# A change to a kernel

A Trainium2 kernel in raw Bass. Each change is traced through the code before it is run; then its result is given, and at the end why.

## The inputs

From the reference program:

~~~python
D_MODEL = 1024
BATCH = 1
SEQ = 2048
DEPTH = 1
GRID_W = 64
CTX_LEN = 256
D_HG = 512
HG_HEADS = 4
HG_DK = D_HG // HG_HEADS
HG_DV = HG_DK
HG_CHUNK = 64
D_RW = D_MODEL - D_HG
RW_HEAD = 64
RW_HEADS = D_RW // RW_HEAD
RW_DECAY_LORA = 32
RW_AAA_LORA = 32
RW_GATE_LORA = 96
HG_COLS = 5 * D_HG
RW_COLS = 3 * D_RW + 2 * RW_DECAY_LORA + RW_AAA_LORA + RW_GATE_LORA
D_IN = HG_COLS + RW_COLS
N_GROUPS = 8
EXPERTS_PER_GROUP = 8
N_EXPERTS = N_GROUPS * EXPERTS_PER_GROUP
TOP_K_INNER = 2
D_EXPERT = 512
MOE_BLOCK = 128
N_MOD = 6
DN_ALPHA = (2.0 * DEPTH) ** 0.25
DN_BETA = (8.0 * DEPTH) ** -0.25
LN_EPS = 1e-5
HEAD_NORM_EPS = 1e-6
RW_GN_EPS = 64e-5
RW_DECAY_SCALE = math.exp(-0.5)
kernel_name = "hybrid_hgrn2_rwkv7_hmoe_dit_block"
~~~

The reference program's inputs, by name, type and shape:

~~~text
x: float32 [1, 2048, 1024]
c: float32 [1, 1024]
ctx: float32 [1, 256, 1024]
c_ctx: float32 [1024]
w_mod: float32 [1, 1024, 6144]
b_mod: float32 [1, 6144]
w_in: float32 [1, 1024, 4288]
w_out: float32 [1, 1024, 1024]
hg_lb_logits: float32 [2, 2, 512]
hg_norm_w: float32 [1, 512]
rw_mu: float32 [1, 1728]
rw_w0: float32 [1, 2, 512]
rw_w_decay2: float32 [1, 2, 32, 512]
rw_a0: float32 [1, 512]
rw_w_a2: float32 [1, 32, 512]
rw_w_g2: float32 [1, 96, 512]
rw_k_k: float32 [1, 512]
rw_k_a: float32 [1, 512]
rw_r_k: float32 [1, 8, 64]
rw_gn_w: float32 [1, 512]
rw_gn_b: float32 [1, 512]
ln1_g: float32 [1, 1024]
ln1_b: float32 [1, 1024]
ln2_g: float32 [1, 1024]
ln2_b: float32 [1, 1024]
moe_w_group: float32 [1, 1024, 8]
moe_b_group: float32 [1, 8]
moe_w_router: float32 [1, 1024, 64]
moe_b_router: float32 [1, 8, 8]
moe_w_gate: float32 [1, 64, 1024, 512]
moe_w_up: float32 [1, 64, 1024, 512]
moe_w_down: float32 [1, 64, 512, 1024]
~~~

## The kernel

This version passes the check below. Parts that the changes do not touch are left out, as marked.

~~~python
import itertools
import math
from contextlib import ExitStack
import concourse.bass as bass
from concourse import mybir
F32 = mybir.dt.float32
I32 = mybir.dt.int32
U32 = mybir.dt.uint32
ALU = mybir.AluOpType
ACT = mybir.ActivationFunctionType
AX = mybir.AxisListType
P = 128
D = 1024
KD = D // P
# ... lines 15 to 17 left out
GROUP = 256
NG = (CTX + LAT) // GROUP
D_HG = 512
HH = 4
# ... lines 22 to 24 left out
LORA = 32
# ... lines 26 to 28 left out
RW_C = 64
RW_STEPS = (CTX + LAT) // RW_C
N_EXP = 64
N_GRP = 8
# ... lines 33 to 44 left out
class Order:
    def __init__(self, eng, sem):
        self.eng, self.sem, self.per, self.g, self.k = eng, sem, 0, 0, 0
# ... lines 48 to 50 left out
    def link(self, ins):
        self.count(ins)
        self.eng.wait_ge(self.sem, self.g * self.per + self.k)
    def repeat(self, first, count, body):
# ... lines 55 to 57 left out
        self.per = self.k
        if count > 1:
            with self.eng.Fori(1, count) as g:
# ... lines 61 to 63 left out
def peel(eng, count, body):
    body(0)
    if count > 1:
        with eng.Fori(1, count) as g:
            body(g)
class Mem:
# ... lines 70 to 72 left out
    def sb(self, name, shape, dt=F32):
        return self.ctx.enter_context(self.nc.sbuf_tensor(f"{self.stage}_{name}", shape, dt))
    def ps(self, name, shape, dt=F32):
        return self.ctx.enter_context(self.nc.psum_tensor(f"{self.stage}_{name}", shape, dt))
# ... lines 77 to 82 left out
def modulation(nc, A, S, K):
    with ExitStack() as ctx:
# ... lines 85 to 89 left out
        row = m.sb("row", [P, 3, 512])
        lbl = m.sb("lb_logits", [P, 2, 2, HH])
        lmax = m.sb("lb_max", [P, 2, HH])
        lexp = m.sb("lb_exp", [P, 2, 2, HH])
        lsum = m.sb("lb_sum", [P, 2, HH])
        zeros = m.sb("zeros", [P, 14 * GRID_W])
        acc = [m.ps(f"acc{j}", [P, 512]) for j in range(3)]
# ... lines 97 to 101 left out
        po, l_sem = m.sem("pool_order"), m.sem("spare_rows_set")
        spare = m.sb("spare_rows", [P, LIST_ROWS // P, 3], I32)
        with nc.Block() as block:
# ... lines 105 to 130 left out
            def _(pool):
# ... lines 132 to 138 left out
                nc.gpsimd.memset(K["ident"][:], 0.0).then_inc(po, 1)
                pool.wait_ge(po, 1)
                nc.gpsimd.affine_select(out=K["ident"][:], in_=K["ident"][:], compare_op=ALU.not_equal, fill=1.0,
# ... lines 142 to 149 left out
            def _(dve):
# ... lines 151 to 163 left out
                for b in range(3):
                    dve.wait_ge(k_sem, b + 1)
                    for j in range(4):
                        q = slice(32 * j, 32 * j + 2)
                        nc.vector.tensor_tensor(row[q, b, :], acc[b][q, :], row[q, b, :], ALU.add).then_inc(ev_sem, 1)
            @block.tensor
            def _(pe):
                pe.wait_ge(silu_sem, 1)
                for b in range(3):
                    pe.wait_ge(w_sem[b], 16 * KD)
                    for k in range(KD):
                        for j in range(4):
                            c0 = b * 2 * D + j * 512
                            mm = nc.tensor.matmul(acc[b][32 * j:32 * j + 2, :], cs[:, k, :], w[:, k, c0:c0 + 512],
                                                  start=(k == 0), stop=(k == 7))
                    mm.then_inc(k_sem, 1)
def wait(eng, sem, value):
    if not isinstance(value, int) or value > 0:
        eng.wait_ge(sem, value)
def masks(nc, A, S, K):
    with ExitStack() as ctx:
# ... lines 185 to 192 left out
        with nc.Block() as block:
# ... lines 194 to 199 left out
            def _(dve):
# ... lines 201 to 211 left out
                nc.vector.tensor_copy(K["row"][:], si[:, 0:1])
# ... lines 213 to 218 left out
                for l in range(7):
                    o.link(nc.vector.tensor_tensor(xf[:], ge[:, l, :], ge[:, l + 1, :], ALU.subtract))
                    for d in range(2):
                        o.link(nc.vector.tensor_tensor(K["lvl"][:, d, l, :], xf[:], order[:, d, :], ALU.mult))
                o.link(nc.vector.tensor_scalar(xf[:], ge[:, 6, :], -1.0, 1.0, ALU.mult, ALU.add))
                for d in range(2):
                    o.link(nc.vector.tensor_tensor(K["before"][:, d, :], xf[:], order[:, d, :], ALU.mult))
                    o.link(nc.vector.tensor_tensor(K["upto"][:, d, :], K["before"][:, d, :], K["ident"][:], ALU.add))
                for h in range(2):
                    q = slice(h * RW_C, (h + 1) * RW_C)
                    nc.vector.tensor_copy(K["idc"][q, :], K["ident"][q, q])
                    for d in range(2):
                        nc.vector.tensor_copy(K["lvc"][q, d], K["lvl"][q, d, 0:6, q])
                        nc.vector.tensor_copy(K["bu"][q, d, 0, :], K["before"][q, d, q])
                        nc.vector.tensor_copy(K["bu"][q, d, 1, :], K["upto"][q, d, q])
                nc.vector.memset(K["first"][:, 0, :, 0:1], 0.0)
                nc.vector.memset(K["first"][:, 1, :, P - 1:P], 0.0)
                o.link(nc.vector.memset(K["eps"][:], 1e-19))
HG_TASKS = 16
# ... lines 238 to 243 stand in the diff
    lo, hi = v[:, :, 0:half], v[:, :, half:2 * half]
    if d == 0:
        return v, lo, hi, v[:, :, half - 1:half]
    return v, hi, lo, v[:, :, half:half + 1]
class HgrnScan:
    def __init__(self, nc, m, S, K):
        self.nc, self.S, self.K = nc, S, K
        sb, ps, sem = m.sb, m.ps, m.sem
        self.qkf = [[sb(f"qkf{u}{d}", [P, 3, HH, P]) for d in range(2)] for u in range(2)]
        self.v = [[sb(f"v{u}{d}", [P, D_HG]) for d in range(2)] for u in range(2)]
        self.lf = [sb(f"logf{d}", [P, HH, P]) for d in range(2)]
# ... lines 255 to 268 stand in the diff
                 "k_turned k_copied out_done out_copied stored0 stored1 state_done state_updated order_dve state_zero inputs_used turns")
        self.s = {n: sem(n) for n in names.split()}
    def sync(self, sp, n, u):
        s, S = self.s, self.S
        for d in range(2):
            wait(sp, s["inputs_used"], 2 * (n - 2) + d + 1)
            sp.dma_start(self.qkf[u][d][:], S["hg_in"][d, bass.ds(n, 1)].rearrange("n x p h t -> p (n x) h t")).then_inc(s[f"loaded{u}{d}"], 16)
            sp.dma_start(self.v[u][d][:], S["hg_v"][d, bass.ds(n, 1)].rearrange("n p e -> p (n e)")).then_inc(s[f"loaded{u}{d}"], 16)
    def act(self, act, n, u):
        nc, s, K = self.nc, self.s, self.K
        for d in range(2):
# ... lines 280 to 282 left out
            nc.scalar.activation(self.lf[d][:], self.qkf[u][d][:, 2], ACT.Ln, bias=K["eps"][:, 0:1]).then_inc(s["logf"], 1)
        for d in range(2):
# ... lines 285 to 291 left out
            for h in range(HH):
# ... lines 293 to 306 left out
        for d in range(2):
            yield HG_OUT + 0.05 * d + 0.02
            act.wait_ge(s["out_done"], 2 * n + d + 1)
            wait(act, s[f"stored{d}"], 16 * n)
            nc.scalar.activation(self.ob[d][:], self.po[:], ACT.Copy).then_inc(s["out_copied"], 1)
            act.wait_ge(s["out_copied"], 2 * n + d + 1)
            act.dma_start(self.S["hg_o"][d, bass.ds(n, 1)].rearrange("n p (h e) -> p (n h) e", h=HH), self.ob[d][:]).then_inc(s[f"stored{d}"], 16)
    def pool(self, pool, n, u):
        nc, s = self.nc, self.s
        for d in range(2):
            yield HG_ENDS + 0.04 + 0.015 * d
            pool.wait_ge(s["ends_ready"], 2 * n + d + 1)
            nc.gpsimd.tensor_tensor(self.ekb[d][:], self.qkf[u][d][:, 1], self.ekb[d][:], ALU.mult).then_inc(s["k_scaled"], 1)
            wait(pool, s["out_done"], 2 * (n - 1) + d + 1)
            nc.gpsimd.tensor_tensor(self.eb[d][:], self.qkf[u][d][:, 0], self.eb[d][:], ALU.mult).then_inc(s["q_scaled"], 1)
        for t in range(2, HG_TASKS):
# ... lines 323 to 326 left out
            q, k = self.qkf[u][d][:, 0], self.qkf[u][d][:, 1]
# ... lines 328 to 330 left out
            nc.gpsimd.tensor_tensor(zq, level_views(q, d, l)[2], dq, ALU.mult).then_inc(s["z_ready"], 1)
    def pe(self, pe, n, u):
        nc, s = self.nc, self.s
        for t in range(HG_TASKS):
            yield hg_time(t)
            d, r = t % 2, t % 4
# ... lines 337 to 348 stand in the diff
                pe.wait_ge(s["k_scaled"], 2 * n + dd + 1)
                if dd == 0:
                    wait(pe, s["state_updated"], 2 * n)
                else:
                    pe.wait_ge(s["k_copied"], 2 * n + 1)
                for h in range(HH):
                    mm = nc.tensor.transpose(self.pst[:, h, :], self.ekb[dd][:, h, :], self.K["ident"][:])
                mm.then_inc(s["k_turned"], 1)
        for d in range(2):
            yield HG_OUT + 0.05 * d
# ... lines 359 to 370 stand in the diff
            for h in range(HH):
                mm = nc.tensor.matmul(self.pst[:, h, :], self.khT[d][:, h, :], self.v[u][d][:, h * P:(h + 1) * P], start=True, stop=True)
            mm.then_inc(s["state_done"], 1)
    def dve(self, dve, n, u):
        nc, s, K = self.nc, self.s, self.K
        flat = lambda t: t.rearrange("p h t -> p (h t)")
        def difference(t):
# ... lines 378 to 380 left out
                dve.wait_ge(s["summed"], 2 * n + d + 1)
            v, _, _, _ = level_views(self.diff[r][:], d, l)
            bv, _, _, ref = level_views(self.b[d][:], d, l)
            nc.vector.tensor_tensor(v, bv, ref.broadcast_to(bv.shape), ALU.subtract).then_inc(s["diff_ready"], 1)
        def combine_scores(t):
            d = t % 2
            dve.wait_ge(s["scored"], 16 * n + t + 1)
# ... lines 388 to 399 stand in the diff
            wait(dve, s["exp_ready"], 14 * n)
            rev = (lambda a: a) if d == 0 else (lambda a: a[:, ::-1])
            nc.vector.tensor_tensor_scan(rev(flat(self.b[d][:])), rev(flat(K["first"][:, d])), rev(flat(self.lf[d][:])),
                                         0.0, ALU.mult, ALU.add).then_inc(s["summed"], 1)
        order = sorted([(hg_time(t) - 0.12, 0, t) for t in range(2, HG_TASKS)] + [(hg_time(t) + 0.03, 1, t) for t in range(HG_TASKS)])
        for time, kind, t in order:
            yield time
            (difference, combine_scores)[kind](t)
        for d in range(2):
# ... lines 409 to 412 left out
            for h in range(HH):
# ... lines 414 to 416 left out
            if d == 1:
                dve.wait_ge(s["out_done"], 2 * n + 2)
                dve.wait_ge(s["state_updated"], 2 * n + 2)
                nc.vector.memset(K["spare"][:, 0:1], 0.0).then_inc(s["inputs_used"], 2)
def rw_projection(nc, A, S, K):
    with ExitStack() as ctx:
# ... lines 423 to 431 left out
        tp = [m.ps(f"turned{j}", [P, 512]) for j in range(4)]
        mp = [m.ps(f"product{j}", [P, 512]) for j in range(2)]
# ... lines 434 to 440 left out
        with nc.Block() as block:
# ... lines 442 to 579 left out
            def _(pe):
                def turn(g, b):
                    for u in range(2):
# ... lines 583 to 586 left out
                        for k in range(KD):
                            t = nc.tensor.transpose(tp[2 * u + k // 4][:, (k % 4) * P:(k % 4 + 1) * P],
                                                    x[b][:, u, k * P:(k + 1) * P], K["ident"][:])
                            if k % 4 == 3:
                                t.then_inc(s["turned"], 1)
                def products(g, b):
                    pe.wait_ge(s["hT_ready_act"], 8 * g + 8)
                    pe.wait_ge(s["hT_ready_dve"], 8 * g + 8)
                    for o, (c0, width) in enumerate(outs):
# ... lines 596 to 599 left out
                        for k in range(KD):
                            mm = nc.tensor.matmul(mp[o % 2][0:width, 0:GROUP], w_in[:, k, c0 - 5 * D_HG:c0 - 5 * D_HG + width], hT[b][:, k, :],
                                                  start=(k == 0), stop=(k == KD - 1))
                        mm.then_inc(s["product_done"], 1)
# ... lines 604 to 615 left out
HG_OUTS = ([("q", h, h * P) for h in range(HH)] + [("z", h, 2 * D_HG + h * P) for h in range(HH)]
           + [("i", u, D_HG) for u in range(2)] + [("z", 4 + h, 3 * D_HG + h * P) for h in range(HH)] + [("g", u, 4 * D_HG) for u in range(2)])
def out_time(o):
    return 0.01 + 0.98 * sum(2 if HG_OUTS[j][0] in "ig" else 1 for j in range(o)) / 16
class HgProjection:
    def __init__(self, nc, m, S, K):
        self.nc, self.S, self.K = nc, S, K
        self.w, self.hT = K["w_hg"], [m.sb(f"hT{b}", [P, KD, GROUP]) for b in range(2)]
        self.sig, self.sigg = m.sb("sig", [P, 2, 2, GROUP]), m.sb("sig_gate", [P, D_HG])
        self.qo, self.ko, self.fo = (m.sb(f"{x}_out", [P, HH, GROUP]) for x in "qkf")
        self.io, self.go = m.sb("i_out", [P, 2, D_HG]), m.sb("g_out", [P, 2, D_HG])
        self.mp = [m.ps(f"product{j}", [P, 512]) for j in range(4)]
# ... lines 628 to 634 left out
            sp.sem_inc(self.K["turns"], 1)
# ... lines 636 to 662 left out
        for n, per in (("q_stored", 4), ("z_stored", 8), ("i_stored", 4), ("g_stored", 2)):
            pool.wait_ge(self.s[n], 16 * per * NG)
    def act(self, act, g, b):
        nc, s, sig = self.nc, self.s, self.sig
        nth = 0
        for o, (kind, j, _) in enumerate(HG_OUTS):
# ... lines 669 to 676 left out
            elif kind == "z":
# ... lines 678 to 682 left out
    def dve(self, dve, g, b):
        nc, s, K, sig = self.nc, self.s, self.K, self.sig
        first = isinstance(g, int) and g == 0
        nth = 0
        for o, (kind, j, _) in enumerate(HG_OUTS):
# ... lines 688 to 696 left out
            elif kind == "z":
# ... lines 698 to 704 left out
            elif kind == "i":
# ... lines 706 to 719 left out
    def pe(self, pe, g, b):
        nc, s, NO = self.nc, self.s, self.NO
        for o, (kind, j, c0) in enumerate(HG_OUTS):
# ... lines 723 to 727 left out
            for k in range(KD):
                if kind in "ig":
                    mm = nc.tensor.matmul(self.mp[o % 4][:], self.hT[b][:, k, j * P:(j + 1) * P], self.w[:, k, c0:c0 + D_HG],
                                          start=(k == 0), stop=(k == KD - 1))
                else:
                    mm = nc.tensor.matmul(self.mp[o % 4][:, 0:GROUP], self.w[:, k, c0:c0 + P], self.hT[b][:, k, :],
                                          start=(k == 0), stop=(k == KD - 1))
            mm.then_inc(s["product_done"], 1)
PREP_USES = [("decay0", 0, "act"), ("decay1", 1, "act"), ("a", 2, "act"), ("gate", 3, "act"), ("norm", 0, "dve"), ("v", 1, "act"),
             ("beta0", 2, "act"), ("kappa0", 3, "act"), ("beta1", 0, "act"), ("kappa1", 1, "act"), ("bonus", 2, "dve")]
N_USES, ACT_USES, DVE_USES = 11, 9, 2
XW = NPAIR * RW_C
HEAD = 2 * XW + NPAIR
ROW = HEAD + 2 * XW
class RwkvPrep:
    def __init__(self, nc, m, A, S, K):
        self.nc, self.A, self.S, self.K = nc, A, S, K
        sb, sem = m.sb, m.sem
        two = lambda name, shape: [sb(f"{name}{d}", shape) for d in range(2)]
        self.raw = sb("raw", [P, 14, P + 2 * GRID_W])
        self.mix = two("mixed", [P, 14, P])
# ... lines 749 to 751 left out
        self.sw = two("decay_sig", [P, NPAIR, P])
        self.a, self.kx, self.t1 = (sb(x, [P, NPAIR, P]) for x in ("a", "kk", "t1"))
        self.pm, self.pi, self.bt = two("decay", [P, NPAIR, P]), two("inv_decay", [P, NPAIR, P]), two("beta", [P, NPAIR, P])
        self.w = two("operands", [P, 2, HEAD])
        self.tm = two("tokens", [P, 2, D_RW])
        self.vt, self.gt, self.bo = sb("v_tokens", [P, D_RW]), sb("gates", [P, D_RW]), sb("bonus", [P, RH])
        self.pair, self.head = sb("head_blocks", [P, P]), sb("head_select", [P, 2])
        self.first = sb("chunk_starts", [P, 2, 2 * NPAIR, RW_C])
        self.ps = [m.ps(f"bank{j}", [P, 512]) for j in range(4)]
        names = ("consts loaded blocks shifted tanh_done siglora_done filled act_emptied dve_emptied sq_ready norm_ready inv_ready "
# ... lines 762 to 781 left out
    def load(self, sp, q):
        s = self.s
        wait(sp, s["shifted"], q)
        sp.sem_inc(self.K["turns"], 1)
# ... lines 786 to 791 left out
    def store(self, sp, q, ahead):
        S, s, turns = self.S, self.s, self.K["turns"]
# ... lines 794 to 798 left out
        for c in range(2):
            for d in range(2):
                sp.dma_start(S["rw_tm"][d, bass.ds(self.step_of(q, d, c), 1), :, 2, :].rearrange("n s e -> s (n e)"),
                             self.vt[c * RW_C:(c + 1) * RW_C, :]).then_inc(s["v_stored"], 16)
        for d in range(2):
            sp.wait_ge(s["w_ready"], 2 * q + d + 1)
            sp.sem_inc(turns, 1)
            for c in range(2):
                row_n = S["rw_in"][d, bass.ds(self.step_of(q, d, c), 1)].rearrange("n p x -> p (n x)")
                sp.dma_start(row_n[:, 0:HEAD], self.w[d][:, c, :]).then_inc(s[f"w_stored{d}"], 16)
                for x, src in enumerate((self.bt[d], self.pi[d])):
                    sp.dma_start(row_n[:, HEAD + x * XW:HEAD + (x + 1) * XW].rearrange("p (j t) -> p j t", t=RW_C),
                                 src[:, :, c * RW_C:(c + 1) * RW_C]).then_inc(s[f"w_stored{d}"], 16)
        for d in range(2):
            sp.wait_ge(s["act_emptied"], ACT_USES * q + 5 + 2 * d + 2)
            sp.sem_inc(turns, 1)
            for c in range(2):
                sp.dma_start(S["rw_tm"][d, bass.ds(self.step_of(q, d, c), 1), :, 0:2, :].rearrange("n s x e -> s (n x) e"),
                             self.tm[d][c * RW_C:(c + 1) * RW_C]).then_inc(s[f"tm_stored{d}"], 16)
# ... lines 818 to 823 left out
        for n, per in (("g_stored", 1), ("v_stored", 4), ("w_stored0", 6), ("w_stored1", 6), ("tm_stored0", 2), ("tm_stored1", 2), ("b_stored", 1)):
            sp.wait_ge(self.s[n], 16 * per * 2 * NG)
    def pool_start(self, pool):
# ... lines 827 to 834 left out
        o.link(nc.gpsimd.memset(self.first[:, 1, :, RW_C - 1:RW_C], 0.0))
# ... lines 836 to 839 left out
    def act(self, act, q, b):
# ... lines 841 to 845 left out
        act.wait_ge(s["shifted"], q + 1)
# ... lines 847 to 849 left out
        for i in range(3):
# ... lines 851 to 857 left out
            for t in range(NPAIR):
                ins = nc.scalar.activation(dst[:, t, :], self.ps[PREP_USES[i][1]][:, t * P:(t + 1) * P], ACT.Sigmoid, bias=self.col[:, i, t:t + 1])
# ... lines 860 to 863 left out
        nc.scalar.activation(self.gt[:], self.ps[3][:], ACT.Copy).then_inc(s["act_emptied"], 1)
# ... lines 865 to 867 left out
        nc.scalar.activation(self.vt[:], self.ps[1][:], ACT.Copy).then_inc(s["act_emptied"], 1)
# ... lines 869 to 881 left out
        for d in range(2):
            yield 0.62 + 0.14 * d
            for i in range(2):
# ... lines 885 to 888 left out
                nc.scalar.activation(self.tm[d][:, i, :], self.ps[PREP_USES[use][1]][:], ACT.Copy).then_inc(s["act_emptied"], 1)
    def pe(self, pe, q, b):
        nc, s, ps = self.nc, self.s, self.ps
        mix = self.mix[b]
        def emptied(i):
# ... lines 894 to 896 left out
            eng = PREP_USES[j][2]
            per = {"act": ACT_USES, "dve": DVE_USES}[eng]
            wait(pe, s[eng + "_emptied"], per * qq + sum(1 for x in PREP_USES[:j + 1] if x[2] == eng))
# ... lines 900 to 904 left out
        for i in range(3):
            emptied(i)
            src = self.th[i * LORA:(i + 1) * LORA, :] if i < 2 else mix[2 * LORA:3 * LORA, 12, :]
            pe.sem_inc(self.K["turns"], 1)
            for t in range(NPAIR):
                mm = nc.tensor.matmul(ps[i][:, t * P:(t + 1) * P], self.w2[i * LORA:(i + 1) * LORA, t * P:(t + 1) * P], src, start=True, stop=True)
            mm.then_inc(s["filled"], 1)
        pe.wait_ge(s["siglora_done"], q + 1)
        emptied(3)
        pe.sem_inc(self.K["turns"], 1)
        nc.tensor.matmul(ps[3][:], self.sg[:], self.g2[:], start=True, stop=True).then_inc(s["filled"], 1)
# ... lines 916 to 918 left out
        pe.sem_inc(self.K["turns"], 1)
        nc.tensor.matmul(ps[0][:], self.pair[:], self.t1[:].rearrange("p t c -> p (t c)"), start=True, stop=True).then_inc(s["filled"], 1)
        emptied(5)
        pe.sem_inc(self.K["turns"], 1)
        for t in range(4):
            mm = nc.tensor.transpose(ps[1][:, t * P:(t + 1) * P], mix[:, 8 + t, :], self.K["ident"][:])
        mm.then_inc(s["filled"], 1)
        for d in range(2):
            yield 0.58 + 0.14 * d
            pe.wait_ge(s["w_ready"], 2 * q + d + 1)
            for i in range(2):
                use = 6 + 2 * d + i
                emptied(use)
                pe.sem_inc(self.K["turns"], 1)
                for t in range(4):
                    mm = nc.tensor.transpose(ps[PREP_USES[use][1]][:, t * P:(t + 1) * P], (self.bt, self.pi)[i][d][:, t, :], self.K["ident"][:])
                mm.then_inc(s["filled"], 1)
# ... lines 936 to 938 left out
        pe.sem_inc(self.K["turns"], 1)
        for t in range(4):
            mm = nc.tensor.matmul(ps[2][:, 2 * t:2 * t + 2], self.t1[:, t, :], self.head[:], start=True, stop=True)
        mm.then_inc(s["filled"], 1)
    def shift(self, dve, q, b):
# ... lines 944 to 969 left out
        o.link(V.tensor_tensor(mix[:], mix[:], self.mu[:].unsqueeze(2).broadcast_to([P, 14, P]), ALU.mult))
        yield 0.66
        o.link(V.tensor_tensor(mix[:], mix[:], own, ALU.add))
        dve.sem_inc(s["shifted"], 1)
# ... lines 974 to 976 left out
    def dve(self, dve, q, b):
# ... lines 978 to 980 left out
        col = lambda j: self.col[:, j, :].unsqueeze(2).broadcast_to([P, NPAIR, P])
# ... lines 982 to 985 left out
        dve.wait_ge(s["shifted"], q + 1)
# ... lines 987 to 996 left out
        o.link(V.tensor_scalar(flat(t1[:]), self.ps[0][:], 1e-12, None, ALU.max))
# ... lines 998 to 1009 left out
        by_chunk = lambda t: t.rearrange("p j (c t) -> p c j t", t=RW_C)
        for d in range(2):
# ... lines 1012 to 1015 left out
            out = lambda x: w[:, :, x * XW:(x + 1) * XW].rearrange("p c (j t) -> p c j t", t=RW_C)
            kv, pv, ov = by_chunk(kx[:]), by_chunk(pm[:]), out(0)
            first, rest, before, end = (0, slice(1, RW_C), slice(0, RW_C - 1), RW_C - 1) if d == 0 else (RW_C - 1, slice(0, RW_C - 1), slice(1, RW_C), 0)
# ... lines 1019 to 1035 left out
        o.link(V.tensor_copy(self.bo[:], self.ps[2][:, 0:RH]))
# ... lines 1037 to 1044 left out
def side_by_side(*streams):
    live = [[next(x), k, x] for k, x in enumerate(streams)]
    while live:
        first = min(live, key=lambda e: e[0:2])
        first[0] = next(first[2], None)
        if first[0] is None:
            live.remove(first)
def shifted(stream, start, scale):
    for time in stream:
        yield start + scale * time
def group_rounds(eng, body):
    body(0, 0)
    with eng.Fori(0, NG // 2 - 1) as i:
# ... lines 1058 to 1061 left out
def hg_projection_and_prep(nc, A, S, K):
    with ExitStack() as ctx:
        m, mh = Mem(nc, ctx, "prep"), Mem(nc, ctx, "hgp")
        p, h = RwkvPrep(nc, m, A, S, K), HgProjection(nc, mh, S, K)
        K["turns"] = m.sem("turns")
        last = lambda g: isinstance(g, int) and g == NG - 1
        halves = lambda f, eng, g: [shifted(f(eng, 2 * g + j, j), 0.5 * j, 0.5) for j in range(2)]
        with nc.Block() as block:
# ... lines 1070 to 1088 left out
            def _(act):
                group_rounds(act, lambda g, b: side_by_side(h.act(act, g, b), itertools.chain(*halves(p.act, act, g))))
            @block.tensor
            def _(pe):
                group_rounds(pe, lambda g, b: side_by_side(h.pe(pe, g, b), itertools.chain(*halves(p.pe, pe, g))))
            @block.vector
            def _(dve):
                p.omix, p.o = Order(dve, p.s["order_mix"]), Order(dve, p.s["order_dve"])
                drain(p.shift(dve, 0, 0))
                def body(g, b):
                    shifts = [shifted(p.shift(dve, 2 * g + 1, 1), 0.0, 0.5)]
                    if not last(g):
                        shifts.append(shifted(p.shift(dve, 2 * g + 2, 0), 0.5, 0.5))
                    side_by_side(h.dve(dve, g, b), itertools.chain(*halves(p.dve, dve, g)), itertools.chain(*shifts))
# ... lines 1103 to 1106 left out
class RwkvScan:
    N_LOADS = 3
    def __init__(self, nc, m, S, K):
        self.nc, self.S, self.K = nc, S, K
        sb, sem = m.sb, m.sem
        two = lambda f: [[f(u, d) for d in range(2)] for u in range(2)]
        one = lambda name, shape: [sb(f"{name}{d}", shape) for d in range(2)]
        self.row = two(lambda u, d: sb(f"operands{u}{d}", [P, ROW]))
        self.tm = two(lambda u, d: sb(f"tokens{u}{d}", [P, 3, NPAIR, RW_C]))
        self.ar = two(lambda u, d: sb(f"A_rho_beta{u}{d}", [P, NPAIR, 2, RW_C]))
        self.kk = two(lambda u, d: sb(f"kappas{u}{d}", [P, NPAIR, 2, RW_C]))
        self.rt = two(lambda u, d: sb(f"inverse{u}{d}", [P, 2, NPAIR, RW_C]))
        self.x = one("X", [P, NPAIR, RW_C])
        self.al = [[sb(f"A_level{d}{i}", [P, NPAIR, RW_C]) for i in range(2)] for d in range(2)]
        self.st, self.rhs, self.uu, self.y = (one(x, [P, NPAIR, RW_C]) for x in ("state", "rhs", "u", "y"))
        self.pa = [m.ps(f"inverse_bank{d}", [P, 2, NPAIR, RW_C]) for d in range(2)]
        self.pb = [m.ps(f"chain_bank{d}", [P, 2, NPAIR, RW_C]) for d in range(2)]
# ... lines 1124 to 1126 left out
        self.loaded = two(lambda u, d: sem(f"loaded{u}{d}"))
        self.zeroed, self.turns = sem("zeroed"), sem("tensor_turns")
    def part(self, u, d, name):
        c0 = {"alpha": 0, "rho": XW, "beta": HEAD, "kappa": HEAD + XW}[name]
        return self.row[u][d][:, c0:c0 + XW].rearrange("p (j t) -> p j t", t=RW_C)
    def sync(self, sp, n, u):
        S = self.S
        for d in range(2):
            s, got = self.s[d], self.loaded[u][d]
            wait(sp, s["s_ready"], n - 1)
            tok = S["rw_tm"][d, bass.ds(n, 1)].rearrange("n s x (j h e) -> h s (n x) j e", h=2, e=RW_C)
            sp.dma_start(self.row[u][d][:], S["rw_in"][d, bass.ds(n, 1)].rearrange("n p x -> p (n x)")).then_inc(got, 16)
            for h in range(2):
                sp.dma_start(self.tm[u][d][h * RW_C:(h + 1) * RW_C], tok[h]).then_inc(got, 16)
# ... lines 1141 to 1148 left out
    def pe(self, pe, n, u, chain_only=False):
        nc, w, K = self.nc, 1 - u, self.K
        heads = [(j, slice(h * RW_C, (h + 1) * RW_C)) for j in range(NPAIR) for h in range(2)]
# ... lines 1152 to 1210 left out
        def turn(d):
# ... lines 1212 to 1215 left out
            for j, q in heads:
                i = nc.tensor.matmul(self.pa[d][q, 1, j, :], self.rt[u][d][q, 0, j, :], K["idc"][q, :], start=True, stop=True)
# ... lines 1218 to 1247 left out
        for name in RW_ORDER:
            for d in range(2):
# ... lines 1250 to 1253 left out
                elif name == "turn":
# ... lines 1255 to 1257 left out
    def act(self, act, n, u, chain_only=False):
# ... lines 1259 to 1287 left out
        for name in RW_ORDER:
            for d in range(2):
# ... lines 1290 to 1292 left out
                elif name == "turn":
                    yield rw_time(name, d, 1.6)
                    turned(d)
                elif name[:-1] == "cross":
                    yield rw_time(name, d, 1.6)
                    crossed(d, int(name[-1]))
    def store(self, eng, n):
        for d in range(2):
            s = self.s[d]
            eng.wait_ge(s["y_ready"], n)
            eng.dma_start(self.S["rw_y"][d, bass.ds(n - 1, 1)].rearrange("n p j e -> p (n j) e"), self.y[d][:]).then_inc(s["y_stored"], 16)
    def pool(self, pool, n, u):
        nc = self.nc
        for l in range(6):
            for d in range(2):
# ... lines 1308 to 1315 left out
                nc.gpsimd.tensor_tensor(self.al[d][l % 2][:], self.ar[u][d][:, :, 0, :], self.K["lvc"][:, d, l, :].unsqueeze(1).broadcast_to([P, NPAIR, RW_C]),
# ... lines 1317 to 1320 left out
    def dve(self, dve, n, u, chain_only=False):
        nc, K, V, w = self.nc, self.K, self.nc.vector, 1 - u
        def mask(d, k):
# ... lines 1324 to 1329 left out
            V.tensor_tensor(dst[:], self.pa[d][:].rearrange("p a b t -> p (a b t)").rearrange("p (j x t) -> p j x t", j=NPAIR, x=2),
                            K["bu"][:, d].unsqueeze(1).broadcast_to([P, NPAIR, 2, RW_C]), ALU.mult).then_inc(s["masked"], 1)
        def inverse(d, l):
            s = self.s[d]
            rt = self.rt[u][d]
            if l == 0:
                dve.wait_ge(s["level_ready"], 6 * n + 1)
                wait(dve, s["u_psum"], n - 1)
                V.tensor_tensor(rt[:, 0], self.al[d][0][:], K["idc"][:].unsqueeze(1).broadcast_to([P, NPAIR, RW_C]), ALU.add)\
# ... lines 1339 to 1346 left out
        def state(d):
# ... lines 1348 to 1352 left out
            V.tensor_tensor(self.st[d][:], self.st[d][:], self.row[w][d][:, 2 * XW:HEAD].unsqueeze(2).broadcast_to([P, NPAIR, RW_C]),
# ... lines 1354 to 1363 left out
        for name, later, f in steps:
            for d in range(2):
                yield rw_time(name, d, later)
                f(d)
def both_scans(eng, h, r):
    def turn(g):
# ... lines 1370 to 1376 stand in the diff
        h, r = HgrnScan(nc, Mem(nc, ctx, "hg"), S, K), RwkvScan(nc, Mem(nc, ctx, "rw"), S, K)
        with nc.Block() as block:
            @block.sync
            def _(sp):
                def turn(g):
                    for u in range(2):
# ... lines 1383 to 1399 left out
            @block.tensor
            def _(pe):
                both_scans(pe, h.pe, r.pe)
                drain(r.pe(pe, RW_STEPS, 0, True))
            @block.vector
            def _(dve):
# ... lines 1406 to 1412 stand in the diff
    def __init__(self, nc, m, A, S, K):
        self.nc, self.A, self.S, self.K = nc, A, S, K
        sb, sem = m.sb, m.sem
        two = lambda name, shape: [sb(f"{name}{u}", shape) for u in range(2)]
        self.w_out, self.w_rt = sb("w_out", [P, KD, D]), sb("w_router", [P, KD, N_GRP + N_EXP])
        self.rows = {n: sb(n, [P, D]) for n in ("g1", "ln_g", "ln_b", "scale", "shift")}
        self.half = {n: sb(n, [P, D_HG]) for n in ("hg_w", "gn_w", "gn_b")}
        self.b_rt = sb("router_bias", [P, N_GRP + N_EXP])
        self.o = [[sb(f"hg_o{u}{d}", [P, D_HG]) for d in range(2)] for u in range(2)]
        self.y = [[sb(f"rw_y{u}{d}", [P, 2, NPAIR, RW_C]) for d in range(2)] for u in range(2)]
        self.hg, self.rg, self.v, self.bo = two("hg_g", [P, D_HG]), two("rw_g", [P, D_RW]), two("v", [P, D_RW]), two("bonus", [P, RH])
        self.yn, self.sq, self.sq2 = sb("y_sum", [P, D_RW]), sb("squares", [P, D_HG]), sb("squares_rw", [P, D_RW])
        self.hs, self.hr, self.heps = sb("hg_mean_sq", [P, HH]), sb("hg_rstd", [P, HH]), sb("hg_eps", [P, HH])
# ... lines 1426 to 1430 left out
        self.lg, self.m8, self.i8 = sb("logits", [P, N_GRP + N_EXP]), sb("top8", [P, 8]), sb("top8_at", [P, 8], U32)
        self.e8, self.ei8 = sb("top8_in", [P, 8]), sb("top8_in_at", [P, 8], U32)
# ... lines 1433 to 1437 left out
        self.es, self.run, self.rk = sb("both", [P, N_EXP]), K["run"], sb("rank_terms", [P, 2, N_EXP])
        self.pt = [m.ps(f"turned{j}", [P, 512]) for j in range(2)]
        self.py = [m.ps(f"projected{j}", [P, 512]) for j in range(2)]
        self.ph = [m.ps(f"h_turned{j}", [P, 512]) for j in range(2)]
        self.pl, self.pc = m.ps("logits_psum", [P, 512]), m.ps("rank_psum", [P, 512])
# ... lines 1443 to 1466 left out
    def load(self, sp, i, u):
# ... lines 1468 to 1471 left out
        sp.sem_inc(s["turns"], 1)
        sp.dma_start(self.o[u][0][:], S["hg_o"][0, bass.ds(i + 2, 1)].rearrange("n p e -> p (n e)")).then_inc(c, 16)
        sp.dma_start(self.o[u][1][:], S["hg_o"][1, bass.ds((HG_STEPS - 1) - i, 1)].rearrange("n p e -> p (n e)")).then_inc(c, 16)
        for cc in range(2):
            q = slice(cc * RW_C, (cc + 1) * RW_C)
# ... lines 1477 to 1487 left out
        sp.sem_inc(self.s["turns"], 1)
# ... lines 1489 to 1492 left out
        sp.sem_inc(s["turns"], 1)
        sp.dma_start(self.S["x1"][bass.ds(i * P, P), :], self.z[:]).then_inc(s["x1_stored"], 16)
        sp.wait_ge(s["h_ready"], i + 1)
        sp.sem_inc(s["turns"], 1)
# ... lines 1497 to 1500 left out
    def hg_squares(self, act, i, u):
        act.wait_ge(self.s["hg_summed"], i + 1)
        for h in range(HH):
            q = slice(h * P, (h + 1) * P)
            ins = self.nc.scalar.activation(self.sq[:, q], self.o[u][0][:, q], ACT.Square, scale=P ** -0.5, accum_out=self.hs[:, h:h + 1])
        ins.then_inc(self.s["hg_sq"], 1)
    def hg_power(self, pool, i):
# ... lines 1508 to 1511 left out
        G.tensor_tensor(self.hr[:], self.hr[:], self.K["half"][:, 0:HH], ALU.pow).then_inc(s["hg_rstd"], 1)
    def hg_scale(self, act, i, u):
        act.wait_ge(self.s["hg_rstd"], i + 1)
        for h in range(HH):
            q = slice(h * P, (h + 1) * P)
# ... lines 1517 to 1535 left out
    def y_square(self, act, i):
        act.wait_ge(self.s["y_centred"], i + 1)
        self.nc.scalar.activation(self.sq2[:], self.yn[:], ACT.Square, scale=RW_C ** -0.5).then_inc(self.s["y_squared"], 1)
    def v_scale(self, act, i, u):
        act.wait_ge(self.s[f"loaded{u}"], self.got(i, u))
        for h in range(RH):
            q = slice(h * RW_C, (h + 1) * RW_C)
# ... lines 1543 to 1562 left out
    def mean(self, dve, i, u):
# ... lines 1564 to 1570 left out
        o.link(V.tensor_scalar(self.ys[:], self.ys[:], 1.0 / RW_C, None, ALU.mult))
        o.link(V.tensor_tensor(heads(yn), heads(yn), self.ys[:].unsqueeze(2).broadcast_to([P, RH, RW_C]), ALU.subtract))
# ... lines 1573 to 1581 left out
    def rw_gate(self, dve, i, u):
# ... lines 1583 to 1585 left out
        o.link(V.tensor_tensor(heads(yn), heads(yn), self.yr[:].unsqueeze(2).broadcast_to([P, RH, RW_C]), ALU.mult))
# ... lines 1587 to 1593 left out
    def fold(self, dve):
        V, s = self.nc.vector, self.s
        dve.wait_ge(s["w_loaded"], self.N_W)
        for j in range(2):
            q = slice(j * 512, (j + 1) * 512)
# ... lines 1599 to 1610 left out
    def residual(self, dve, i):
# ... lines 1612 to 1616 left out
        for j in range(2):
            q = slice(j * 512, (j + 1) * 512)
# ... lines 1619 to 1638 left out
    def route(self, dve, i):
        V, s, K, o = self.nc.vector, self.s, self.K, self.oc
# ... lines 1641 to 1650 left out
        o.link(V.tensor_tensor(self.pick[:], lg[:, N_GRP:].rearrange("p (g e) -> p e g", g=N_GRP),
                               self.oh[:].unsqueeze(1).broadcast_to([P, 8, N_GRP]), ALU.mult))
# ... lines 1653 to 1658 left out
        o.link(V.scalar_tensor_tensor(self.ei[:], self.gi[:].broadcast_to([P, 2]), float(EPG), self.ei[:], ALU.mult, ALU.add))
# ... lines 1660 to 1674 left out
    def rank(self, dve, i):
        V, s, K, o = self.nc.vector, self.s, self.K, self.od
        o.g, o.k = i, 0
        dve.wait_ge(s["ranks"], i + 1)
        o.link(V.tensor_tensor(self.rk[:], self.e1[:], self.pc[:, 0:N_EXP].unsqueeze(1).broadcast_to([P, 2, N_EXP]), ALU.mult))
# ... lines 1680 to 1685 left out
    def turn(self, pe, src, banks, dst_sem):
        for k in range(KD):
            t = self.nc.tensor.transpose(banks[k // 4][:, (k % 4) * P:(k % 4 + 1) * P], src[:, k * P:(k + 1) * P], self.K["ident"][:])
# ... lines 1689 to 1700 left out
    def logits(self, pe, i):
# ... lines 1702 to 1705 left out
        for k in range(KD):
            mm = self.nc.tensor.matmul(self.pl[:, 0:N_GRP + N_EXP], self.hT[:, k, :], self.w_rt[:, k, :], start=(k == 0), stop=(k == KD - 1))
        mm.then_inc(s["logits_done"], 1)
# ... lines 1709 to 1713 left out
    def project(self, pe, i):
# ... lines 1715 to 1717 left out
        for j in range(2):
            if isinstance(i, int) and i == 0:
                pe.wait_ge(s["folded"], KD * (j + 1))
            for k in range(KD):
                mm = self.nc.tensor.matmul(self.py[j][:], self.mT[:, k, :], self.w_out[:, k, j * 512:(j + 1) * 512], start=(k == 0), stop=(k == KD - 1))
        mm.then_inc(s["projected"], 1)
EPG = N_EXP // N_GRP
def readout_turns(eng, turn):
    for j in range(-1, 4):
        turn(j, j % 2)
    with eng.Fori(2, (N_TILES - 2) // 2) as g:
# ... lines 1729 to 1825 left out
class Dispatch:
    def __init__(self, nc, m, S, K, onehot):
        self.nc, self.S, self.K, self.onehot = nc, S, K, onehot
# ... lines 1829 to 1831 left out
        per = lambda name, dt=F32: m.sb(name, [P, 2 * N_TILES], dt)
# ... lines 1833 to 1835 left out
        self.row = m.sb("token_slots", [P, N_TILES, 2, 3], I32)
        self.ps = m.ps("counts_psum", [P, 512])
        names = "order counted places_ready rows_ready scattered table_ready table_turned tables_done".split()
        self.s = {n: m.sem(f"disp_{n}") for n in names}
    def pe_count(self, pe):
        K = self.K
        self.nc.tensor.matmul(self.ps[:, 0:N_EXP], K["ones"][:], K["run"][:], start=True, stop=True).then_inc(self.s["counted"], 1)
    def pe_tables(self, pe):
        pe.wait_ge(self.s["table_ready"], 1)
        for c in range(2):
            for h in range(2):
                x = (2 * c + h) * P
                i = self.nc.tensor.matmul(self.ps[0:1, x:x + P], self.table[:, c, h:h + 1], self.K["ident"][:], start=True, stop=True)
        i.then_inc(self.s["table_turned"], 1)
    def dve(self, dve):
        V, K, s = self.nc.vector, self.K, self.s
        o = Order(dve, s["order"])
        n, p = self.n, self.p
        per_token = lambda t: t.unsqueeze(1).broadcast_to([P, 2 * N_TILES, N_EXP])
# ... lines 1855 to 1860 left out
        o.link(V.tensor_scalar(self.cnt[:], self.ps[:, 0:N_EXP], float(BLK - 1), None, ALU.add))
        whole(self.nblk[:], self.whole[:], self.cnt[:], BLK)
        o.link(V.tensor_tensor_scan(self.incl[:], K["one"][:].broadcast_to([P, N_EXP]), self.nblk[:], 0.0, ALU.mult, ALU.add))
# ... lines 1864 to 1870 left out
        o.link(V.tensor_tensor(self.onehot, per_token(K["iota"][:]), K["expert"][:].unsqueeze(2).broadcast_to([P, 2 * N_TILES, N_EXP]), ALU.is_equal))
# ... lines 1872 to 1884 left out
            o.link(V.tensor_scalar(p[:, h, 0:1], K["row"][:], float(h * P), None, ALU.add))
# ... lines 1886 to 1897 left out
        o.link(V.tensor_copy(K["block"][:].rearrange("o a b -> o (a b)"), self.ps[0:1, :]))
# ... lines 1899 to 1912 left out
def experts(nc, A, S, K):
    KF = D_EXP // P
    H = slice(64, P)
    with ExitStack() as ctx:
        m = Mem(nc, ctx, "exp")
        two = lambda name, shape, dt=F32: [m.sb(f"{name}{u}", shape, dt) for u in range(2)]
        wg, wu, wd = ([m.sb(f"w_{x}{r}", shape) for r in range(LANES)] for x, shape in (("gate", [P, KD, D_EXP]), ("up", [P, KD, D_EXP]), ("down", [P, KF, D])))
        both = m.sb("rows_and_rowsT", [P, 2, D])
        xb, xT = both[:, 0], both[:, 1].rearrange("p (k t) -> p k t", k=KD)
        disp = Dispatch(nc, m, S, K, both[:].rearrange("p a (b e) -> p (a b) e", e=N_EXP))
        tok, slot = m.sb("row_token", [P, 1], I32), two("row_slot", [P, 1], I32)
        hid, hT, yb = two("hidden", [P, D_EXP]), two("hiddenT", [P, KF, 64]), two("out", [P, 512])
        px = [m.ps(f"rows_turned{j}", [P, 512]) for j in range(2)]
        pgu, pd = [m.ps(f"gate_up{u}", [P, 512]) for u in range(2)], [m.ps(f"down{u}", [P, 512]) for u in range(2)]
        ph = m.ps("hidden_turned", [P, KF, 64])
# ... lines 1928 to 1931 left out
        def steps(eng, body):
            eng.wait_ge(disp.s["tables_done"], 1)
            n = eng.value_load(K["steps"][0:1, 0:1], min_val=1, max_val=MAX_BLOCKS // LANES)
            body(0)
            with eng.Fori(1, n) as g:
                body(g)
            return n
        with nc.Block() as block:
# ... lines 1940 to 1951 left out
                        sp.sem_inc(s["turns"], 1)
# ... lines 1953 to 1956 left out
                        sp.sem_inc(s["turns"], 1)
# ... lines 1958 to 1964 left out
                    pool.sem_inc(s["turns"], 1)
# ... lines 1966 to 1969 left out
                    pool.sem_inc(s["turns"], 1)
# ... lines 1971 to 1974 left out
                    pool.sem_inc(s["turns"], 1)
# ... lines 1976 to 1980 left out
                    pool.sem_inc(s["turns"], 1)
# ... lines 1982 to 1999 left out
                pool.sem_inc(s["turns"], 1)
# ... lines 2001 to 2042 left out
            def _(pe):
                def rows(g, j):
# ... lines 2045 to 2047 left out
                    for k in range(4):
                        t = nc.tensor.transpose(px[j][:, k * P:(k + 1) * P], v[:, 4 * j + k, :], K["ident"][:])
# ... lines 2050 to 2056 left out
                    pe.sem_inc(s["turns"], 1)
# ... lines 2058 to 2064 left out
                def turn(g, u):
                    pe.wait_ge(s["hid_ready"], 2 * g + u + 1)
                    wait(pe, s["hT_ready"], 2 * g + u)
                    pe.sem_inc(s["turns"], 1)
                    v = hid[u][H].rearrange("t (p k) -> t k p", k=KF)
                    for k in range(KF):
                        i = nc.tensor.transpose(ph[:, k, :], v[:, k, :], K["ident"][H, H])
# ... lines 2072 to 2078 left out
                    pe.sem_inc(s["turns"], 1)
# ... lines 2080 to 2100 left out
def combine(nc, A, S, K):
    with ExitStack() as ctx:
# ... lines 2103 to 2111 left out
        def tiles(eng, body):
            for u in range(2):
                body(u, u)
            with eng.Fori(1, N_TILES // 2) as g:
# ... lines 2116 to 2124 left out
                    sp.sem_inc(s["turns"], 1)
# ... lines 2126 to 2175 left out
def scratch(nc, kind=None):
# ... lines 2177 to 2179 left out
    return {
        "mod": t("mod", (2, 6 * D)),
        "hg_in": t("hg_in", (2, HG_STEPS, 3, P, HH, P)),
# ... lines 2183 to 2189 left out
        "rw_tm": t("rw_tm", (2, RW_STEPS, RW_C, 3, D_RW)),
        "rw_y": t("rw_y", (2, RW_STEPS, P, NPAIR, RW_C)),
# ... lines 2192 to 2198 left out
def constants(nc, ctx):
    def sb(name, shape, dt=F32):
        return ctx.enter_context(nc.sbuf_tensor(f"const_{name}", shape, dt))
    return {"ident": sb("ident", [P, P]), "ones": sb("ones", [P, P]), "half": sb("minus_half", [P, 32]),
            "lb": sb("lb", [P, 2, HH]), "omlb": sb("one_minus_lb", [P, 2, HH]), "spare": sb("spare", [P, 32])}
def later_constants(nc, ctx):
    def sb(name, shape, dt=F32):
        return ctx.enter_context(nc.sbuf_tensor(f"const_{name}", shape, dt))
    return {"one": sb("one", [P, 1]), "lt": sb("earlier_tokens", [P, P]), "iota": sb("iota", [P, N_EXP]),
            "run": sb("counts_so_far", [P, N_EXP]), "expert": sb("experts", [P, 2 * N_TILES]), "rank": sb("ranks", [P, 2 * N_TILES]),
            "weight": sb("weights", [P, 2 * N_TILES + 2]), "place": sb("places", [P, 2 * N_TILES + 2], U32),
            "row": sb("row_index", [P, 1]), "block": sb("block_expert_new", [1, 2, 2 * P], I32), "steps": sb("steps", [P, 1], I32)}
def scan_constants(nc, ctx):
    def sb(name, shape, dt=F32):
        return ctx.enter_context(nc.sbuf_tensor(f"const_{name}", shape, dt))
    return {"lvl": sb("level_masks", [P, 2, 7, P]), "before": sb("before_mask", [P, 2, P]), "upto": sb("upto_mask", [P, 2, P]),
            "lvc": sb("level_masks64", [P, 2, 6, RW_C]), "bu": sb("before_upto64", [P, 2, 2, RW_C]), "idc": sb("ident64", [P, RW_C]),
            "first": sb("chunk_starts", [P, 2, HH, P]),
            "eps": sb("eps", [P, 1])}
def program(nc, A, out, S, stages=None):
    with ExitStack() as ctx, ExitStack() as scan_ctx, ExitStack() as hg_ctx:
        K = constants(nc, ctx)
# ... lines 2221 to 2249 left out
~~~

## The check

Each version is built for the chip and then run in the instruction-level simulator with its race detector on. The run must end, and the outputs must be finite and agree with the reference within bounds. A version can fail by a data race, a semaphore race, a deadlock, NaN or inf, wrong values, a read of memory that it has not written, or a refusal by the build. The simulator fills memory that was never written with NaN and refuses most reads of bytes that still belong to an earlier tile.

## Change 1, to the kernel above

~~~diff
--- before.py
+++ after.py
@@ -238,6 +238,7 @@
 HG_LOG, HG_SUM, HG_ENDS, HG_OUT = 0.0, 0.02, 0.045, 0.90
 def hg_time(t):
     return 0.10 + 0.048 * t
+HALF = (slice(0, RW_C), slice(RW_C, P))
 def level_views(tile, d, level):
     half = 1 << level
     v = tile.rearrange("p h (b m) -> p (h b) m", m=2 * half)
@@ -255,14 +256,15 @@
         self.b = [sb(f"logf_sum{d}", [P, HH, P]) for d in range(2)]
         self.diff = [sb(f"exponent{r}", [P, HH, P]) for r in range(4)]
         self.z = [sb(f"scaled_qk{r}", [P, HH, P]) for r in range(4)]
-        self.sc = [sb(f"scores{d}", [P, HH, P]) for d in range(2)]
+        self.sc = [sb(f"scores{d}", [P, HH, RW_C]) for d in range(2)]
+        self.sc6 = [sb(f"scores_across{d}", [P, HH, RW_C]) for d in range(2)]
         self.eb = [sb(f"decay_from_start{d}", [P, HH, P]) for d in range(2)]
         self.ekb = [sb(f"decay_to_end{d}", [P, HH, P]) for d in range(2)]
         self.khT = [sb(f"k_tokens{d}", [P, HH, P]) for d in range(2)]
         self.dl = [sb(f"decay_chunk{d}", [P, HH]) for d in range(2)]
         self.st = [sb(f"state{d}", [P, HH, P]) for d in range(2)]
         self.ob = [sb(f"o{d}", [P, HH, P]) for d in range(2)]
-        self.psc = [ps(f"score_psum{r}", [P, HH, P]) for r in range(2)]
+        self.psc = [ps(f"score_psum{r}", [P, HH, P])[:, :, 0:RW_C] for r in range(2)]
         self.pst = ps("state_psum", [P, HH, P])
         self.po = ps("out_psum", [P, HH, P])
         names = ("loaded00 loaded01 loaded10 loaded11 logf summed diff_ready exp_ready z_ready scored combined vec_ready ends_ready q_scaled k_scaled "
@@ -337,12 +339,14 @@
             wait(pe, s["combined"], 16 * n + t - 2 + 1)
             if t < 2:
                 pe.wait_ge(s[f"loaded{u}{d}"], 16 * (n - u) + 32)
-                for h in range(HH):
-                    mm = nc.tensor.matmul(self.psc[t % 2][:, h, :], self.qkf[u][d][:, 1, h, :], self.qkf[u][d][:, 0, h, :], start=True, stop=True)
+                k, q = self.qkf[u][d][:, 1], self.qkf[u][d][:, 0]
             else:
                 pe.wait_ge(s["z_ready"], 14 * n + t - 1)
-                for h in range(HH):
-                    mm = nc.tensor.matmul(self.psc[t % 2][:, h, :], self.z[r][:, h, :], self.z[r][:, h, :], start=True, stop=True)
+                k, q = self.z[r], self.z[r]
+            pe.sem_inc(s["turns"], 1)
+            for h in range(HH):
+                for a, b in ((0, 0), (1, 1)) if t < 14 else ((d, 1 - d),):
+                    mm = nc.tensor.matmul(self.psc[t % 2][HALF[a], h, :], k[:, h, HALF[a]], q[:, h, HALF[b]], start=True, stop=True)
             mm.then_inc(s["scored"], 1)
             if t in (3, 4):
                 dd = t - 3
@@ -359,12 +363,15 @@
             pe.wait_ge(s["q_scaled"], 2 * n + d + 1)
             pe.wait_ge(s["combined"], 16 * n + 14 + d + 1)
             if d == 0 and isinstance(n, int) and n == 0:
-                pe.wait_ge(s["state_zero"], 2)
+                pe.wait_ge(s["state_zero"], 4)
             wait(pe, s["state_updated"], 2 * (n - 1) + d + 1)
             wait(pe, s["out_copied"], 2 * n + d)
             for h in range(HH):
                 nc.tensor.matmul(self.po[:, h, :], self.eb[d][:, h, :], self.st[d][:, h, :], start=True, stop=False)
-                mm = nc.tensor.matmul(self.po[:, h, :], self.sc[d][:, h, :], self.v[u][d][:, h * P:(h + 1) * P], start=False, stop=True)
+                v = self.v[u][d][:, h * P:(h + 1) * P]
+                nc.tensor.matmul(self.po[HALF[1 - d], h, :], self.sc6[d][:, h, :], v, start=False, stop=False)
+                for a in range(2):
+                    mm = nc.tensor.matmul(self.po[HALF[a], h, :], self.sc[d][HALF[a], h, :], v[HALF[a]], start=False, stop=True)
             mm.then_inc(s["out_done"], 1)
             pe.wait_ge(s["k_copied"], 2 * n + 2)
             wait(pe, s["state_updated"], 2 * n + d)
@@ -388,12 +395,15 @@
             wait(dve, s["combined"], 16 * n + t - 1)
             if t < 2:
                 wait(dve, s["out_done"], 2 * (n - 1) + d + 1)
-                nc.vector.tensor_tensor(self.sc[d][:], self.psc[t % 2][:], K["ident"][:].unsqueeze(1).broadcast_to([P, HH, P]),
+                nc.vector.tensor_tensor(self.sc[d][:], self.psc[t % 2][:], K["idc"][:].unsqueeze(1).broadcast_to([P, HH, RW_C]),
                                         ALU.mult).then_inc(s["combined"], 1)
+            elif t < 14:
+                dve.sem_inc(s["turns"], 1)
+                nc.vector.copy_predicated(self.sc[d][:], K["lvc"][:, d, t // 2 - 1, :].bitcast(U32).unsqueeze(1).broadcast_to([P, HH, RW_C]),
+                                          self.psc[t % 2][:]).then_inc(s["combined"], 1)
             else:
-                dve.sem_inc(s["turns"], 1)
-                nc.vector.copy_predicated(self.sc[d][:], K["lvl"][:, d, t // 2 - 1, :].bitcast(U32).unsqueeze(1).broadcast_to([P, HH, P]),
-                                          self.psc[t % 2][:]).then_inc(s["combined"], 1)
+                wait(dve, s["out_done"], 2 * (n - 1) + d + 1)
+                nc.vector.tensor_copy(self.sc6[d][HALF[d]], self.psc[t % 2][HALF[d]]).then_inc(s["combined"], 1)
         for d in range(2):
             yield HG_SUM + 0.01 * d
             dve.wait_ge(s["logf"], 2 * n + d + 1)
@@ -1370,7 +1380,7 @@
         for u in range(2):
             k = 2 * g + u
             two = itertools.chain(shifted(r(eng, 2 * k, 0), 0.0, 0.5), shifted(r(eng, 2 * k + 1, 1), 0.5, 0.5))
-            side_by_side(two, h(eng, k, u))
+            side_by_side(two, shifted(h(eng, k, u), 0.25, 1.0))
     peel(eng, HG_STEPS // 2, turn)
 def scans(nc, A, S, K):
     with ExitStack() as ctx:
@@ -1406,7 +1416,8 @@
                 r.zero_dve(dve)
                 for d in range(2):
                     nc.vector.memset(h.st[d][:], 0.0).then_inc(h.s["state_zero"], 1)
-                dve.wait_ge(h.s["state_zero"], 2)
+                    nc.vector.memset(h.sc6[d][:], 0.0).then_inc(h.s["state_zero"], 1)
+                dve.wait_ge(h.s["state_zero"], 4)
                 both_scans(dve, h.dve, r.dve)
                 drain(r.dve(dve, RW_STEPS, 0, True))
 class Readout:
~~~

### Trace

1. The diff by hunk.
 - `HALF` is two slices, 0:64 and 64:128.
 - `sc` shrinks to [P, HH, 64], `sc6` of that shape is new, and `psc` becomes a view of columns 0:64 per head in a full bank.
 - PE scoring now makes 64x64 blocks, with a new `turns` increment.
 - The PE output stage waits `state_zero` at 4. `po` gets four matmuls per head.
 - DVE combine uses `idc` and `lvc`, and t=14,15 becomes a plain copy into `sc6` with an `out_done` wait.
 - `both_scans` shifts the h stream by 0.25.
 - Two more memsets increment `state_zero`.

2. Names and space. `RW_C` and `P` stand at module level above `HALF`. `sc` was 2 x 2048 bytes per partition. Now `sc` and `sc6` are 2 x 1024 each, so the SBUF total is unchanged. PSUM: `psc` still allocates [P, 4, 128] fp32, 2 KiB, one bank each. With `pst`, `po`, `inverse_bank` x2 and `chain_bank` x2 (4 x 128 fp32 each) the count is 8 banks, none shared.

3. Do the scoring matmuls form the right blocks? At t=0, d=0: `psc[0][0:64, h, :]` is `k[:, h, 0:64]`.T @ `q[:, h, 0:64]`, and a=1 writes partitions 64:128 from columns 64:128. Contraction is 128, M=64, N=64, output starts 0 and 64, which are legal column tiles. Rows are keys, columns are queries in the same half. At t=2..13 the level is t//2-1 = 0..5, and 2*half is at most 64, so every block pair lies inside one half. At t=14, d=0 the pair is (0, 1): keys 0:64, queries 64:128. At t=15, d=1 the pair is (1, 0): keys 64:128, queries 0:64. `level_views` for d=1 swaps hi and lo, so that orientation agrees.

4. Are `start=True` clears harmful here? The Trainium skill's PSUM page says first_mm clears bits of the bank and quadrants but no data. Every score matmul is a single-instruction group, so data of earlier heads stays.

5. The combines. At t<2 `sc[d]` gets psc times `idc`; masks fills `idc` for both halves from `ident[q, q]`, so all 64 columns are written. At t=2..13 the mask is `lvc[:, d, l, :]`, shape [P, 64], l 0..5, within its size 6. It is copied from `lvl[q, d, 0:6, q]`, the same key/query orientation as the old mask, cut to the diagonal halves. Its bitcast and broadcast give [P, 4, 64], matching output and data. One input is in PSUM, and all starts are at partition 0. `masks` writes `lvc` in its own earlier block.

6. Does dropping the mask at t=14 change values? `lvl` 6 is `ge[6] - ge[7]` times `order`, the whole off-diagonal block for that direction. The copied region `psc[HALF[d]]` is exactly keys of that block by its queries, all 64 columns. Nothing needs masking. PE writes only that half at t=14 and 15, and DVE reads only that half; the stale half is not read.

7. Output accumulation at d=0, h=0. The first matmul writes po[0:128] with start, setting bits on four quadrants. `sc6[0]` is [128, 64], keys 64:128 zero, accumulating into po[64:128]. Then sc[0:64] with v[0:64] goes to po[0:64], and sc[64:128] with v[64:128] to po[64:128]. Each query gets the state term, its own half, and the cross half if it is later. For d=1 the target is po[0:64] and zeros lie at keys 0:64. The bits are still set when each adds; head 1's start clears bits of head 0 only after head 0 finished.

8. Could the two half-row matmuls collide? Row tile 0 writes quadrants 0 and 1, row tile 64 writes quadrants 2 and 3. The PSUM page quotes a per-bank caution for row tiles, while its measured collision is two row tiles into one bank and quadrant. Array tiles (0,0) and (64,64) never hit a common quadrant. The K=128 matmuls around them occupy both row groups in the columns they share, so array cells overlap. Some residual doubt stays with the stricter wording. The printed `RwkvScan` turn writes the same pattern, halves `q` of one bank from matching rows.
 The increment sits on the last matmul; the tensor page says matmuls complete in program order, so `out_done` covers all.

9. Who writes `sc6` before PE reads it? Memsets of both full tiles increment `state_zero`, with `st` making 4. DVE waits for 4 before any copy, closing memset against copy. PE waits 4 at n=0, d=0, and `combined` at 16n+15, which includes t=14; for d=1 it is 16n+16, which includes t=15. DVE's combine chain waits `combined` 16n+t-1, so the combine of t-2 is done; the increments all come from DVE's compute instructions, in program order.

10. Is `sc6` overwritten while read? At n=0 the wait value is -1 or 0 and is skipped. At n=1, d=0 it is `out_done` >= 1, d=1 it is >= 2. At n=17, d=0 it is 33, the output of step 16. Each is exactly the last reader. `sc` keeps its own wait at t<2.

11. Reuse of psc: PE at t waits `combined` 16n+t-1, so the combine of t-2 is done; for t=0 that is 16n-1, step n-1's t=14. DVE waits `scored` 16n+t+1. Bank access by PE and DVE alternates.

12. `turns`: it exists in the names, and no printed line of the scan waits on it. PE adds 16 per step and DVE 12. A `sem_inc` like these that nobody waits on decides nothing. Hidden lines might touch it; none is shown.

13. Can the 0.25 shift make a cycle? `shifted` adds one constant to every h time, on each engine that goes through `both_scans`. Within h and within r, relative order is unchanged, and each dependency still goes from a lower (round, time) to a higher one, as the h and r streams exchange no semaphores in printed code. h times past 1.0 still drain in the same round. SP's order lies in omitted lines, yet `HgrnScan.sync` waits on `inputs_used` of step n-2, so it never needs this round's late h work to feed this round's r. The new `out_done` wait reaches back one round.

14. The operands of the new copy: PSUM source and SBUF output both start at partition 0 or 64, fp32, 64 partitions, legal for VectorE. `v[HALF[a]]` and `sc[d][HALF[a]]` start on the same partition, as matmul operands need.

15. Weighing. No count, shape or block disagrees. The riskiest new access is PE's full-height read of `sc6`, closed by `pe.wait_ge(s["state_zero"], 4)` together with the `combined` wait. The leftover risks are the row-tile pair in `po` and the unseen SP order. The forecast is that the version passes.

Verdict before the run: it passes the check (chance of passing: 88 in 100).

### Result

The version passed the check. It also gave the right result on a Trainium2 chip.

## Why change 1 passed

A near version failed with a data race:

~~~text
PsumBankConflict: PSUM bank conflict (core 0): PE WRITE(hg_out_psum) and the earlier PE WRITE(hg_out_psum) both use PSUM bank 3, partitions 64-95, and nothing orders them: the earlier instruction is PE instruction #3886 and engine PE is only synchronized with PE instructions through #3880. PSUM collision: two Tensor Engine matmuls from different row tiles (stationary operands at SBUF partitions 0 and 64, tiling mode 64x64) write the same PSUM bank quadrant (partitions 64-127 and 64-127) without ordering. The PE array runs different row tiles of one tiling mode concurrently; on trn2 this is NRT error 1004 (PSUM_COLLISION) at 4 or more fp32 columns per matmul and silently wrong sums at 1-2 col [cut]
~~~

From that version to this one:

~~~diff
--- before.py
+++ after.py
@@ -364,5 +364,5 @@
             pe.wait_ge(s["combined"], 16 * n + 14 + d + 1)
             if d == 0 and isinstance(n, int) and n == 0:
-                pe.wait_ge(s["state_zero"], 2)
+                pe.wait_ge(s["state_zero"], 4)
             wait(pe, s["state_updated"], 2 * (n - 1) + d + 1)
             wait(pe, s["out_copied"], 2 * n + d)
@@ -370,5 +370,5 @@
                 nc.tensor.matmul(self.po[:, h, :], self.eb[d][:, h, :], self.st[d][:, h, :], start=True, stop=False)
                 v = self.v[u][d][:, h * P:(h + 1) * P]
-                nc.tensor.matmul(self.po[HALF[1 - d], h, :], self.sc6[d][HALF[d], h, :], v[HALF[d]], start=False, stop=False)
+                nc.tensor.matmul(self.po[HALF[1 - d], h, :], self.sc6[d][:, h, :], v, start=False, stop=False)
                 for a in range(2):
                     mm = nc.tensor.matmul(self.po[HALF[a], h, :], self.sc[d][HALF[a], h, :], v[HALF[a]], start=False, stop=True)
@@ -1417,5 +1417,6 @@
                 for d in range(2):
                     nc.vector.memset(h.st[d][:], 0.0).then_inc(h.s["state_zero"], 1)
-                dve.wait_ge(h.s["state_zero"], 2)
+                    nc.vector.memset(h.sc6[d][:], 0.0).then_inc(h.s["state_zero"], 1)
+                dve.wait_ge(h.s["state_zero"], 4)
                 both_scans(dve, h.dve, r.dve)
                 drain(r.dve(dve, RW_STEPS, 0, True))
~~~

The easiest place to break is the `po` bank, where three products meet in one half (64 to 127 at d=0, 0 to 63 at d=1) and two in the other. The Trainium skill's PSUM page says two TensorE writes from different row tiles of one tiling mode into one bank and quadrant collide.

The near version read `self.sc6[d][HALF[d], h, :]` with `v[HALF[d]]`. At d=0 that is a 64-row matmul from row tile 0 into `po` partitions 64 to 127. `self.sc[d][HALF[a], h, :]` at a=1 then writes the same partitions from row tile 64. The message gives exactly these tiles and partitions, mode 64x64, and no other printed 64-row matmul into `po` writes partitions 64 to 127 from row tile 0, so the pair is this one at d=0; it does not name the head. At d=1 the mirror pair would meet in partitions 0 to 63 (not run).

Here `self.sc6[d][:, h, :], v` contracts over all 128 rows, so it is no separate row tile beside either neighbour. The two remaining 64x64 products go to disjoint quadrants: row tile 0 to 0 to 63, row tile 64 to 64 to 127.

Reading all rows needs zeros in the half that `tensor_copy` never writes. `nc.vector.memset(h.sc6[d][:], 0.0)` writes them, and both waits on `state_zero` at 4 cover two `st` and two `sc6` memsets.

The trace in hindsight. Step 8 decided it: the 64-row pair never meets in a quadrant, and the K=128 product uses both row groups. Step 9 closed the zero fill with four increments. Step 8's "residual doubt" is settled: the simulator raised no conflict and the chip gave the right result. Step 15 ranked the `sc6` read above the `po` bank, though the near version failed in the bank. Step 13 rested on left-out lines of the SP, and its "lower (round, time) to a higher one" was asserted without listing the waits; the pass shows only that no deadlock arose.

To carry over. When a matmul into a shared PSUM accumulator is cut to half its contraction rows, list the row tile, tiling mode and output quadrants of each matmul to that bank, and see that no two row tiles of one tiling mode share a quadrant without ordering. When the full height is read instead, find who zeroes the half that is never copied.
